# A change to a kernel

A Trainium2 kernel in Tile. Each change is traced through the code before it is run; then its result is given, and at the end why.

## The inputs

From the reference program:

~~~python
D_MODEL = 1024
BATCH = 1
SEQ = 1024
DEPTH = 1
DEC_BATCH = 1
DEC_SEQ = 1024
PAST_LEN = 128
D_CONV = D_MODEL
CONV_WIDTH = 3
GLA_HEADS = 4
GLA_DK = D_MODEL // 2
GLA_DV = D_MODEL
HEAD_K = GLA_DK // GLA_HEADS
HEAD_V = GLA_DV // GLA_HEADS
GATE_RANK = 16
GATE_TEMP = 16.0
CHUNK = 64
EPS = 1e-6
SPLIT_SIZES = (D_CONV, D_CONV, D_CONV, D_CONV,
               GLA_DK, GLA_DK, GLA_DV, GLA_DV,
               GATE_RANK, GATE_RANK,
               D_MODEL, D_MODEL)
N_IN = sum(SPLIT_SIZES)
kernel_name = 'hybrid_conv_gla_bidir_encoder'
_drawn_inputs = setup_inputs
def setup_inputs(seed: int = 0) -> dict:
    key = jax.random.key(seed)
    ks = jax.random.split(key, 24)
    f32 = jnp.float32
    nrm = lambda k, shape, s: jax.random.normal(k, shape, f32) * s
    return {
        'x_prompt': nrm(ks[0], (BATCH, SEQ, D_MODEL), 1.0),
        'x_sample': nrm(ks[1], (DEC_BATCH, DEC_SEQ, D_MODEL), 1.0),
        'c_prompt': nrm(ks[2], (BATCH, D_MODEL), 1.0),
        'c_sample': nrm(ks[3], (DEC_BATCH, D_MODEL), 1.0),
        'w_ada': nrm(ks[4], (DEPTH, D_MODEL, 3 * D_MODEL), 0.5 * D_MODEL ** -0.5),
        'b_ada': nrm(ks[5], (DEPTH, 3 * D_MODEL), 0.02),
        'norm_g': 1.0 + nrm(ks[6], (DEPTH, D_MODEL), 0.02),
        'w_in': nrm(ks[7], (DEPTH, D_MODEL, N_IN), D_MODEL ** -0.5),
        'conv_w': nrm(ks[8], (DEPTH, CONV_WIDTH, D_CONV), CONV_WIDTH ** -0.5),
        'conv_b': nrm(ks[9], (DEPTH, D_CONV), 0.02),
        'w_gate_f': nrm(ks[10], (DEPTH, GATE_RANK, GLA_DK), GATE_RANK ** -0.5),
        'b_gate_f': 1.0 + nrm(ks[11], (DEPTH, GLA_DK), 0.5),
        'w_gate_b': nrm(ks[12], (DEPTH, GATE_RANK, GLA_DK), GATE_RANK ** -0.5),
        'b_gate_b': 1.0 + nrm(ks[13], (DEPTH, GLA_DK), 0.5),
        'gla_norm_g': 1.0 + nrm(ks[14], (DEPTH, GLA_DV), 0.02),
        'w_a_out': nrm(ks[15], (DEPTH, D_CONV, D_MODEL), D_CONV ** -0.5),
        'w_b_out': nrm(ks[16], (DEPTH, GLA_DV, D_MODEL), GLA_DV ** -0.5),
        'w_out': nrm(ks[17], (DEPTH, D_MODEL, D_MODEL), D_MODEL ** -0.5),
        'final_norm_g': 1.0 + nrm(ks[18], (D_MODEL,), 0.02),
    }
def setup_inputs(seed=0):
    import zlib
    import numpy as np
    out = dict(_drawn_inputs(seed))
    spreads = {}
    factors = {'b_ada': 3.341,
     'norm_g': 7.175,
     'conv_b': 64.0,
     'w_gate_b': 28.408,
     'gla_norm_g': 64.0,
     'final_norm_g': 8.321,
     'w_gate_f': 8.0,
     'b_gate_f': 8.0,
     'b_gate_b': 8.0,
     'w_b_out': 2.79}
    for name, (base, spread) in spreads.items():
        noise = np.random.default_rng([zlib.crc32(name.encode()), seed]).standard_normal(out[name].shape)
        drawn = base * np.exp(spread * noise) if base else spread * noise
        out[name] = __import__('jax').numpy.asarray(drawn.astype(out[name].dtype))
    for name, factor in factors.items():
        out[name] = (out[name] * factor).astype(out[name].dtype)
    return out
~~~

## The kernel

This version passes the check below. Parts that the changes do not touch are left out, as marked.

~~~python
from contextlib import ExitStack
from itertools import chain
import numpy as np
import concourse.bass as bass
import concourse.tile as tile
from concourse import mybir
from concourse.masks import make_identity
from concourse._compat import with_exitstack
F32 = mybir.dt.float32
F32R = mybir.dt.float32r
U8 = mybir.dt.uint8
AF = mybir.ActivationFunctionType
ALU = mybir.AluOpType
P = 128
D = 1024
KT = D // P
L = 1024
TB = L // P
HALF = 512
NH = 4
DV = 256
RANK = 16
EPS = 1e-6
LEVELS = (1, 2, 4, 8, 16, 32, 64)
MASKED = (1, 2, 4, 8, 16)
DEEP = 41.0
W_AB, W_AC, W_AX, W_AZ, W_Q, W_K, W_V, W_BZ, W_MA, W_MB, W_A, W_B, W_ADA, W_GATE = (
    0, 8, 16, 24, 32, 36, 40, 48, 56, 64, 72, 80, 88, 104)
NTILES = 112
NBIG, NSMALL, NW, NRAW = 18, 6, 4, 6
AHEAD = 4, 6
LENGTHS = (8, 5, 3, 2.5, 4, 2, 2)
LENGTH = 8 + 7 * 5 + 2 * 3 + 4 * 2.5 + 4 * 4 + 2 * 2 + 2 * 2
B11, B21, B22, B12 = "11", "21", "22", "12"
QUADRANTS = {B11: (0, 0), B12: (0, 1), B21: (1, 0), B22: (1, 1)}
V_C, V_NG, V_CB, V_GG, V_CW, V_BF, V_BB, V_ADA = 0, 16, 24, 32, 40, 64, 68, 72
NVEC = 96
def sub_ap(t, off, dims):
    a = t[:, :] if len(t.shape) == 2 else t[:, :, :]
    return bass.AP(a.tensor, a.offset + off, [list(a.ap[0])] + [list(x) for x in dims])
@with_exitstack
def encoder_kernel(ctx, tc, x_p, x_s, x_t, weights, w_lr, w_gate, w_out, vectors, b_gate, final_norm_g, masks, y_p, y_s):
# ... lines 43 to 46 left out
    const = ctx.enter_context(tc.tile_pool(name="const", bufs=1))
    sb = ctx.enter_context(tc.tile_pool(name="sb", bufs=1))
    psd = ctx.enter_context(tc.tile_pool(name="psd", bufs=4, space=bass.MemoryType.PSUM))
    psl = ctx.enter_context(tc.tile_pool(name="psl", bufs=2, space=bass.MemoryType.PSUM))
    psm = ctx.enter_context(tc.tile_pool(name="psm", bufs=2, space=bass.MemoryType.PSUM))
    dram = ctx.enter_context(tc.tile_pool(name="dram", bufs=1, space=bass.MemoryType.DRAM))
    def big(name, dtype=F32, shape=(P, 2, L)):
        return sb.tile(list(shape), dtype, name=name, tag="big", bufs=NBIG)
    def small(name, dtype=F32, shape=(P, L)):
        return sb.tile(list(shape), dtype, name=name, tag="small", bufs=NSMALL)
    def dense_ps():
        return psd.tile([P, HALF], F32, name="ps")
    def level_ps():
        return psl.tile([P, HALF], F32, name="pl")
    def misc_ps():
        return psm.tile([P, HALF], F32, name="pm")
    ident = const.tile([P, P], F32, name="ident")
    make_identity(nc, ident)
    vecs = const.tile([P, NVEC], F32, name="vecs")
    mod = const.tile([P, KT, 2, 2], F32, name="mod")
    s1 = const.tile([P, KT, 2], F32, name="s1")
    nbg = const.tile([P, 8], F32, name="nbg")
    consts = const.tile([P, 8], F32, name="consts")
    mhalf, eps = consts[:, :4], consts[:, 4:5]
    nc.vector.memset(mhalf, -0.5)
    nc.vector.memset(eps, EPS)
    ones = const.tile([P, P], F32R, name="ones")
    nc.vector.tensor_scalar(out=ones, in0=ident, scalar1=0.0, scalar2=1.0, op0=ALU.mult, op1=ALU.add)
    sc = const.tile([P, 2, KT], F32, name="sc")
    mk = const.tile([P, len(MASKED), P], U8, name="mk")
    q_d, k_d, v_d, z_d, t_d = ([dram.tile([NH, P, 2, L], F32, name=f"{n}_d{s}") for s in range(2)] for n in "qkvzt")
    kept_d = dram.tile([36, 7, P, 2 * HALF], F32, name="kept_d")
    g_d = [dram.tile([2 * KT, P, L], F32, name=f"g_d{s}") for s in range(2)]
    m1_d = [dram.tile([KT, P, L], F32, name=f"m1_d{s}") for s in range(2)]
    ta_d = [dram.tile([KT, P, L], F32, name=f"ta_d{s}") for s in range(2)]
    ob_d = [dram.tile([KT, P, L], F32, name=f"ob_d{s}") for s in range(2)]
    mg_d = [dram.tile([P, KT, L], F32, name=f"mg_d{s}") for s in range(2)]
    r1_d = dram.tile([P, L], F32, name="r1_d")
    lr_d = [dram.tile([96, L], F32, name=f"lr_d{s}") for s in range(2)]
    gb_d = dram.tile([2, P, D], F32, name="gb_d")
    def staged(src, queue=lambda load: None):
        raw = sb.tile([P, HALF], F32, name="raw", tag="raw", bufs=NRAW)
        queue(nc.sync.dma_start(out=raw, in_=src))
        return raw
    def split(hi, lo, raw, engine):
        high = nc.scalar.copy(out=hi, in_=raw)
        engine.tensor_sub(out=lo, in0=raw, in1=hi.bitcast(F32))
        return high
    def load_w(i, w=None, **kw):
        with tc.high_priority(offset=30):
            parts = []
            raws = [staged(weights[i][:, half * HALF:(half + 1) * HALF], **kw) for half in range(2)]
            for half, raw in enumerate(raws):
                t = sb.tile([P, 2, 4, P], F32R, name="w", tag="w", bufs=NW) if w is None else w[:, half]
                split(t[:, 0], t[:, 1], raw.rearrange("p (k c) -> p k c", c=P), nc.vector)
                parts.append(t)
        return lambda k: (parts[k // 4][:, 0, k % 4, :], parts[k // 4][:, 1, k % 4, :])
    def product(out, terms, first=True, last=True):
        n = len(terms)
        for i, ((ahi, alo), (bhi, blo)) in enumerate(terms):
            nc.tensor.matmul(out, ahi, bhi, start=(first and i == 0), stop=False)
            nc.tensor.matmul(out, ahi, blo, start=False, stop=False)
            nc.tensor.matmul(out, alo, bhi, start=False, stop=(last and i == n - 1))
    def mm3(out, lhs, rhs, ks=range(KT), first=True, last=True):
        product(out, [(lhs(k), rhs(k)) for k in ks], first, last)
    class Moving:
        def __init__(self):
            self.hi, self.lo, self.th, self.tl = [None] * 4, [None] * 4, [None] * 4, [None] * 4
        def act(self, k, sl):
            return self.hi[k % 4][:, k // 4, sl], self.lo[k % 4][:, k // 4, sl]
        def operand(self, o, k):
            if o in QUADRANTS:
                kh, c = QUADRANTS[o]
                return self.act(k + 4 * kh, slice(c * HALF, (c + 1) * HALF))
            return self.th[k][:, o, :], self.tl[k][:, o, :]
        def sums(self, k, x):
            t = big("t", shape=(P, 4, HALF))
            b11, b12, b21, b22 = (x[:, r, c * HALF:(c + 1) * HALF] for r in range(2) for c in range(2))
            nc.vector.tensor_sub(out=t[:, 0, :], in0=b12, in1=b11)
            nc.vector.tensor_sub(out=t[:, 1, :], in0=b22, in1=t[:, 0, :])
            nc.vector.tensor_sub(out=t[:, 2, :], in0=b22, in1=b12)
            nc.vector.tensor_sub(out=t[:, 3, :], in0=b21, in1=t[:, 1, :])
            return t
        def sum_parts(self, k, t):
            self.th[k], self.tl[k] = big("th", F32R, (P, 4, HALF)), big("tl", F32R, (P, 4, HALF))
            for o in range(0, 4, 2):
                split(self.th[k][:, o:o + 2, :], self.tl[k][:, o:o + 2, :], t[:, o:o + 2, :], nc.vector)
        def quadrant_parts(self, k, x):
            self.hi[k], self.lo[k] = big("hi", F32R), big("lo", F32R)
            for r in range(2):
                split(self.hi[k][:, r, :], self.lo[k][:, r, :], x[:, r, :], nc.vector)
    def stationary(load, keep=None):
        def new():
            return sb.tile([P, 2, 4 * P], F32R, name="w", tag="w", bufs=NW)
        def kept(t, n):
            if keep is not None:
                nc.sync.dma_start(out=kept_d[keep, n], in_=t.bitcast(F32).rearrange("p a c -> p (a c)"))
            return [t[:, 0, :], t[:, 1, :]]
        def parts(a, n):
            t = new()
            split(t[:, 0, :], t[:, 1, :], a, nc.vector)
            return kept(t, n)
# ... lines 149 to 153 left out
        x = sb.tile([P, 4 * P], F32, name="s1", tag="s1", bufs=1)
# ... lines 155 to 160 left out
        yield parts(a11, 2)
        made = parts(a12, 3)
        nc.vector.tensor_sub(out=a12, in0=a12, in1=a11)
        yield made
        yield parts(a21, 4)
        yield parts(a22, 5)
        yield parts(a12, 6)
    def loaded(keep):
        yield None
        for n in range(7):
            if n % 2:
                t = []
                for i in range(2):
                    x = sb.tile([P, 4 * P], F32R, name="wk", tag="raw", bufs=NRAW)
                    nc.sync.dma_start(out=x.bitcast(F32), in_=kept_d[keep, n][:, i * HALF:(i + 1) * HALF])
                    t.append(x)
                yield t
            else:
                t = sb.tile([P, 2, 4 * P], F32R, name="w", tag="w", bufs=NW)
                nc.sync.dma_start(out=t.bitcast(F32).rearrange("p a c -> p (a c)"), in_=kept_d[keep, n])
                yield [t[:, 0, :], t[:, 1, :]]
    def fast(jobs, mv):
        P1, P5, P6, P2, P7, P4, P3 = range(7)
        moving = {P1: B11, P5: 0, P6: 1, P2: B21, P7: 2, P4: 3, P3: B22}
        steps = [(n - late, i) for n in range(len(jobs) + 1)
                 for i, late in ((P1, 0), (P5, 0), (P4, 1), (P6, 0), (P3, 1), (P2, 0), (P7, 0))
                 if 0 <= n - late < len(jobs)]
        ops = []
        def make():
            gens = [iter(())] * (len(jobs) + 1)
            def begin(n):
                if n < len(jobs):
                    gens[n] = jobs[n][0]()
                    next(gens[n])
            begin(0)
            for n, i in steps:
                if i == P6:
                    begin(n + 1)
                ops.append(next(gens[n]))
                yield
        maker = make()
        state = [{} for _ in jobs]
        for n, i in steps:
            load, place, there = jobs[n]
            while len(ops) < AHEAD[load.ready]:
                if next(maker, 0) == 0:
                    break
            job = state[n]
            first = i in (P1, P5, P2)
            if first:
                job[i] = level_ps() if i == P1 else dense_ps()
            ps = job[{P6: P1, P7: P1, P4: P1, P3: P5}.get(i, i)]
            whi, wlo = ops.pop(0)
            for k in range(4):
                (mhi, mlo), cs = mv.operand(moving[i], k), slice(k * P, (k + 1) * P)
                nc.tensor.matmul(ps, whi[:, cs], mhi, start=(first and k == 0), stop=False, skip_group_check=True)
                nc.tensor.matmul(ps, whi[:, cs], mlo, start=False, stop=False, skip_group_check=True)
                nc.tensor.matmul(ps, wlo[:, cs], mhi, start=False, stop=(k == 3), skip_group_check=True)
            if i in (P1, P6):
                job[i, "keep"] = sb.tile([P, HALF], F32, name="keep", tag="keep", bufs=3)
                nc.scalar.copy(out=job[i, "keep"], in_=ps)
            elif i == P5:
                if load.even:
                    nc.vector.tensor_copy(out=place(1, 1), in_=ps)
                else:
                    nc.scalar.copy(out=place(1, 1), in_=ps)
            elif i == P2:
                nc.vector.tensor_add(out=place(0, 0), in0=ps, in1=job[P1, "keep"])
                there(0, 0)
            elif i == P7:
                nc.vector.tensor_add(out=place(1, 1), in0=ps, in1=place(1, 1))
                there(1, 1)
            elif i == P4:
                nc.scalar.copy(out=place(1, 0), in_=ps)
                there(1, 0)
            elif i == P3:
                nc.vector.tensor_add(out=place(0, 1), in0=ps, in1=job[P6, "keep"])
                there(0, 1)
            yield
    def pair(i, j, place, there):
        done = [0, 0]
        def quarter(r, c):
            done[r] += 1
            if done[r] == 2:
                there(r)
        return Stationary(lambda n, kh: staged(weights[(i, j)[n]][:, kh * HALF:(kh + 1) * HALF])), place, quarter
    class Stationary:
        def __init__(self, load):
            self.load, self.keep, self.ready, self.even = load, None, False, False
        def __call__(self):
            return loaded(self.keep) if self.ready else stationary(self.load, self.keep)
    def value_tile(i, n, kh):
        raw = sb.tile([P, HALF], F32, name="raw", tag="raw", bufs=NRAW)
        nc.sync.dma_start(out=raw.rearrange("p (k c) -> p k c", c=P),
                          in_=weights[i + kh].rearrange("p (k c) -> p k c", c=2 * P)[:, :, n * P:(n + 1) * P])
        return raw
    def halves(i, use, act, w=None):
        w = w or load_w(i)
        for t in range(2):
            sl = slice(t * HALF, (t + 1) * HALF)
            ps = dense_ps()
            for ks in (range(KT // 2), range(KT // 2, KT)):
                mm3(ps, w, lambda k: act(k, sl), ks=ks, first=(ks[0] == 0), last=(ks[0] > 0))
                if ks[0]:
                    use(ps, sl)
                yield
    def group(items, act):
        ws = [load_w(i) for i, _ in items]
        pss = [[dense_ps(), dense_ps()] for _ in items]
        for k in range(KT):
            for w, ps in zip(ws, pss):
                for t in range(2):
                    mm3(ps[t], w, lambda k: act(k, slice(t * HALF, (t + 1) * HALF)), ks=[k], first=(k == 0), last=(k == KT - 1))
            yield
        for (_, use), ps in zip(items, pss):
            for t in range(2):
                use(ps[t], slice(t * HALF, (t + 1) * HALF))
    def run(steps):
        for _ in steps:
            pass
    def rms_scale(ss, n, width, name):
        r = sb.tile([P, n], F32, name=name, bufs=2)
        nc.gpsimd.tensor_scalar(out=r, in0=ss, scalar1=1.0 / width, scalar2=EPS,
                                op0=ALU.mult, op1=ALU.add)
        nc.gpsimd.tensor_tensor(out=r, in0=r, in1=mhalf[:, :n], op=ALU.pow)
        return r
    def over_features(parts, out, first=True, last=True):
        for i, x in enumerate(parts):
            for t in range(2):
                nc.tensor.matmul(out(t), ones if x.dtype == F32R else ones.bitcast(F32), x[:, t * HALF:(t + 1) * HALF],
                                 start=(first and i == 0), stop=(last and i == len(parts) - 1))
    def token_scale(sums, out, tmp):
        for t in range(2):
            y, m = out[:, t * HALF:(t + 1) * HALF], tmp[:, t * HALF:(t + 1) * HALF]
            nc.scalar.activation(out=y, in_=sums[t], func=AF.Abs_reciprocal_sqrt, scale=1.0 / D, bias=eps)
            nc.scalar.activation(out=m, in_=y, func=AF.Square, scale=1.0 / 32.0)
            nc.vector.scalar_tensor_tensor(out=m, in0=sums[t], scalar=D * EPS, in1=m, op0=ALU.add, op1=ALU.mult)
            nc.vector.scalar_tensor_tensor(out=y, in0=m, scalar=3.0, in1=y, op0=ALU.subtract, op1=ALU.mult)
    def scale(s, f, x, r):
        nc.vector.scalar_tensor_tensor(out=x, in0=x, scalar=s1[:, f, s:s + 1], in1=r, op0=ALU.mult, op1=ALU.mult)
    def shift(s, f, mv, x, sl):
        by = mod[:, f, 0, s:s + 1]
        hi, lo = mv.act(f, sl)
        nc.scalar.activation(out=hi, in_=x, func=AF.Identity, bias=by)
        nc.vector.scalar_tensor_tensor(out=lo, in0=x, scalar=by, in1=hi.bitcast(F32), op0=ALU.add, op1=ALU.subtract)
    order = []
    def after(later, sooner):
        tc.add_manual_dep(later.ins, sooner.ins.name, mybir.DependencyInfo(
            mybir.DependencyClass.NoSync, mybir.DependencyReason.DATA), reason="order")
    def queue(load):
        if order:
            after(load, order[-1])
        order.append(load)
    def ada(i):
        ps = misc_ps()
        for kg in range(2):
            raw = small("araw", shape=(P, 4, 2 * P))
            queue(nc.sync.dma_start(out=raw, in_=weights[i + kg].rearrange("p (k c) -> p k c", c=2 * P)))
            for k in range(4):
                nc.tensor.matmul(ps[:2, :2 * P], sc[:, :, 4 * kg + k], raw[:, k, :], start=(kg + k == 0), stop=(kg * k == 3))
        return ps[:2, :2 * P], raw[:2, 0, :]
    def start(mv):
        rows = small("rows", shape=(NVEC, P))
        queue(nc.sync.dma_start(out=rows, in_=vectors))
        vps = misc_ps()
        nc.tensor.transpose(out=vps[:, :NVEC], in_=rows, identity=ident[:NVEC, :NVEC])
        nc.vector.tensor_copy(out=vecs, in_=vps[:, :NVEC])
        nc.vector.tensor_scalar_mul(out=vecs[:, V_NG:V_NG + KT], in0=vecs[:, V_NG:V_NG + KT], scalar1=-0.5)
        nc.vector.tensor_scalar_mul(out=nbg, in0=vecs[:, V_BF:V_BF + 8], scalar1=-1.0 / 16.0)
        nc.scalar.activation(out=sc.rearrange("p s k -> p (s k)"), in_=vps[:, V_C:V_C + 16], func=AF.Sigmoid)
        nc.gpsimd.tensor_mul(out=sc.rearrange("p s k -> p (s k)"), in0=sc.rearrange("p s k -> p (s k)"),
                             in1=vecs[:, V_C:V_C + 16])
        nc.scalar.activation(out=consts[:, 5:6], in_=sc[:, 0, :1], func=AF.Abs_reciprocal_sqrt, bias=eps)
        xT = [big("xT") for _ in range(KT // 2)]
        sums = [level_ps(), level_ps()]
        def tokens(i):
            sq = big("sq")
            for b in range(2):
                queue(nc.sync.dma_start(out=xT[i][:, b, :], in_=x_t[0, i + 4 * b]))
                nc.scalar.activation(out=sq[:, b, :], in_=xT[i][:, b, :], func=AF.Square)
            last = i == KT // 2 - 1
            if not last:
                nc.vector.tensor_add(out=sq[:, 0, :], in0=sq[:, 0, :], in1=sq[:, 1, :])
            over_features([sq[:, b, :] for b in range(1 + last)], lambda t: sums[t], i == 0, last)
        def feature(f):
            ps, mrow = ada(W_ADA + 2 * f)
            yield
            nc.vector.tensor_copy(out=mrow, in_=ps)
            tp = misc_ps()
            for j in range(2):
                nc.tensor.matmul(tp[:, 2 * j:2 * j + 2], mrow[:, j * P:(j + 1) * P], ident[:2, :2], start=True, stop=True)
            nc.vector.tensor_tensor(out=mod[:, f], in0=tp[:, :4].rearrange("p (j s) -> p j s", s=2),
                                    in1=sub_ap(vecs, V_ADA + f, [[KT, 2], [0, 2]]), op=ALU.add)
            nc.vector.tensor_scalar(out=s1[:, f, :], in0=mod[:, f, 1, :], scalar1=1.0,
                                    scalar2=vecs[:, V_NG + f:V_NG + f + 1], op0=ALU.add, op1=ALU.mult)
            yield
        first = []
        def products(f, t):
            sl = slice(t * HALF, (t + 1) * HALF)
            for w, ps in zip(first, banks):
                mm3(ps[t], w, lambda k: mv.act(k, sl), ks=[f], first=(f == 0), last=(f == KT - 1))
        def weights_of(i):
            first.append(load_w((W_AC, W_AX, W_AZ)[i], w=big("wf", F32R, (P, 2, 2, 4, P)) if i == 2 else None, queue=queue))
        features = chain(*[feature(f) for f in range(KT)])
        next(features)
# ... lines 366 to 371 left out
        rr = small("rr")
        token_scale(sums, rr, small("tmp"))
        weights_of(1)
        next(features)
        weights_of(2)
        banks = [[dense_ps(), dense_ps()], [dense_ps(), dense_ps()], [level_ps(), level_ps()]]
        def halves_of(f):
            if f < 4:
                mv.hi[f], mv.lo[f] = big("hi", F32R), big("lo", F32R)
            for t in range(2):
                sl = slice(t * HALF, (t + 1) * HALF)
                x = xT[f % 4][:, f // 4, sl]
                scale(0, f, x, rr[:, sl])
                shift(0, f, mv, x, sl)
                yield
        run(halves_of(0))
        next(features)
        for f in range(KT):
            ahead = halves_of(f + 1) if f + 1 < KT else iter(())
            for t in range(2):
                products(f, t)
                next(ahead, None)
                next(features, None)
        def sums_of(k):
            for b in range(2):
                nc.scalar.activation(out=xT[k][:, b, :], in_=xT[k][:, b, :], func=AF.Identity,
                                     bias=mod[:, k + 4 * b, 0, 0:1])
            mv.sum_parts(k, mv.sums(k, xT[k]))
        return [[(b[t], slice(t * HALF, (t + 1) * HALF)) for t in range(2)] for b in banks], sums_of
    def gate_rows():
        acc = big("gacc")
        for k in range(KT):
            for t in range(2):
                sl = slice(t * HALF, (t + 1) * HALF)
                raw = staged(weights[W_GATE + k][:, sl])
                for seq in range(2):
                    out, by = acc[:, seq, sl], sc[:, seq, k:k + 1]
                    if k == 0:
                        nc.vector.tensor_scalar_mul(out=out, in0=raw, scalar1=by)
                    else:
                        nc.vector.scalar_tensor_tensor(out=out, in0=raw, scalar=by, in1=out, op0=ALU.mult, op1=ALU.add)
            yield
        bias = small("bias")
        nc.sync.dma_start(out=bias, in_=b_gate.broadcast_to([P, D]))
        yield
        for seq in range(2):
            parts = big("gp", F32R)
            split(parts[:, 0, :], parts[:, 1, :], acc[:, seq, :], nc.vector)
            sums = [misc_ps(), misc_ps()]
            over_features((parts[:, 0, :], parts[:, 1, :]), lambda t: sums[t])
            for t in range(2):
                sl = slice(t * HALF, (t + 1) * HALF)
                nc.vector.tensor_add(out=acc[:, seq, sl], in0=sums[t], in1=bias[:, sl])
            nc.scalar.dma_start(out=gb_d[seq], in_=acc[:, seq, :])
            yield
    def prepare():
        acc = small("acc")
        for i in range(KT):
            for t in range(2):
                sl = slice(t * HALF, (t + 1) * HALF)
                x = staged(x_t[1, i][:, sl])
                nc.scalar.activation(out=x if i else acc[:, sl], in_=x, func=AF.Square)
                if i:
                    nc.vector.tensor_add(out=acc[:, sl], in0=acc[:, sl], in1=x)
# ... lines 436 to 439 left out
        over_features(parts, lambda t: sums[t])
        token_scale(sums, acc, small("tmp"))
        nc.scalar.dma_start(out=r1_d, in_=acc)
        yield
    def refill(mv, src, scaled):
        rr = None
        if scaled:
            rr = small("rr")
            nc.sync.dma_start(out=rr, in_=r1_d)
        def load(k):
            x = big("x")
            nc.sync.dma_start(out=x, in_=src[k::4].rearrange("b p t -> p b t"))
            return x
        def prepared(k, x):
            if scaled:
                for b in range(2):
                    scale(1, k + 4 * b, x[:, b, :], rr)
                    nc.scalar.activation(out=x[:, b, :], in_=x[:, b, :], func=AF.Identity,
                                         bias=mod[:, k + 4 * b, 0, 1:2])
            return mv.sums(k, x)
        if not scaled:
            for k in range(4):
                x = load(k)
                yield
                mv.quadrant_parts(k, x)
                yield
            return
        for k in range(4):
            x = load(k)
            yield
            t = prepared(k, x)
            yield
            mv.quadrant_parts(k, x)
            yield
            mv.sum_parts(k, t)
            yield
    def projections(s, mv, started):
        def tile_of(kind, r=None):
            made = {}
            def place(r, c):
                sl = slice(c * HALF, (c + 1) * HALF)
                if kind == "big":
                    if "t" not in made:
                        made["t"] = big("pair")
                    return made["t"][:, r, sl]
                for i in range(2):
                    if i not in made:
                        made[i] = small("single")
                return made[i if r is None else r][:, sl]
            return place
        whole = slice(0, L)
        def taps(ct, pr):
            w = [vecs[:, V_CW + 8 * i + ct:V_CW + 8 * i + ct + 1] for i in range(3)]
            u = small("u")
            nc.scalar.activation(out=u, in_=pr, func=AF.Identity, scale=w[1], bias=vecs[:, V_CB + ct:V_CB + ct + 1])
            for i, src, dst in ((0, slice(0, L - 1), slice(1, L)), (2, slice(1, L), slice(0, L - 1))):
                nc.vector.scalar_tensor_tensor(out=u[:, dst], in0=pr[:, src], scalar=w[i], in1=u[:, dst],
                                               op0=ALU.mult, op1=ALU.add)
            return u
        def row(place, r):
            a = place(r, 0)
            return bass.AP(a.tensor, a.offset, [list(a.ap[0]), [1, L]])
        def silu(z, sg):
            nc.scalar.activation(out=sg, in_=z, func=AF.Sigmoid)
            nc.vector.tensor_mul(out=z, in0=z, in1=sg)
        def conv_jobs(ct):
            pc, px, pz, pb = tile_of("big"), tile_of("big"), tile_of("small"), tile_of("small")
            us = {}
            def x_there(r):
                nc.vector.tensor_mul(out=row(pc, r), in0=row(pc, r), in1=row(px, r))
                us[r] = taps(ct + r, row(pc, r))
            def z_there(r):
                silu(row(pz, r), row(px, r))
                nc.vector.tensor_mul(out=us[r], in0=us[r], in1=row(pz, r))
            def b_there(r):
                nc.vector.tensor_mul(out=us[r], in0=us[r], in1=row(pb, r))
                nc.scalar.dma_start(out=ta_d[s][ct + r], in_=us[r])
            return [pair(w + ct, w + ct + 1, p, there) for w, p, there in (
                (W_AC, pc, lambda r: None), (W_AX, px, x_there), (W_AZ, pz, z_there), (W_AB, pb, b_there))]
        def last_conv_jobs(ct):
            p1, p2 = tile_of("big"), tile_of("big")
            u, done = [], []
            def cx_there(r):
                done.append(r)
                if len(done) == 2:
                    nc.vector.tensor_mul(out=row(p1, 0), in0=row(p1, 0), in1=row(p1, 1))
                    u.append(taps(ct, row(p1, 0)))
            def zb(r):
                done.append(r)
                if r == 0:
                    silu(row(p2, 0), row(p1, 1))
                    nc.vector.tensor_mul(out=u[0], in0=u[0], in1=row(p2, 0))
                if len(done) == 4:
                    nc.vector.tensor_mul(out=u[0], in0=u[0], in1=row(p2, 1))
                    nc.scalar.dma_start(out=ta_d[s][ct], in_=u[0])
            return [pair(W_AC + ct, W_AX + ct, p1, cx_there), pair(W_AZ + ct, W_AB + ct, p2, zb)]
        def out_job(i, dst, gate=None):
            p = tile_of("small")
            def there(r):
                if gate == "silu":
                    silu(row(p, r), small("sg"))
                elif gate:
                    nc.scalar.activation(out=row(p, r), in_=row(p, r), func=AF.Sigmoid)
                nc.scalar.dma_start(out=dst[r], in_=row(p, r))
            load, place, quarter = pair(i, i + 1, p, there)
            if W_V <= i < W_BZ:
                load.load = lambda n, kh: value_tile(i, n, kh)
            return load, place, quarter
        jobs = []
        if started:
            first_conv(s, mv, started, taps, silu)
        for ct in range(1, 7, 2):
            jobs += conv_jobs(ct)
        jobs += last_conv_jobs(KT - 1)
        n_conv = len(jobs)
        for w, d in ((W_Q, q_d), (W_K, k_d)):
            jobs.append(out_job(w, [d[s][r, :, 0, :] for r in range(2)]))
        for g in range(NH):
            jobs.append(out_job(W_V + 2 * g, [v_d[s][g, :, r, :] for r in range(2)]))
            jobs.append(out_job(W_BZ + 2 * g, [z_d[s][g, :, r, :] for r in range(2)], "silu"))
        for f in range(0, KT, 2):
            jobs.append(out_job(W_MA + f, [g_d[s][f + r] for r in range(2)], "sigmoid"))
        for n, (load, _, _) in enumerate(jobs):
            load.keep, load.ready, load.even = n, s == 1, n >= n_conv
        if not started:
            run(low_ranks(s, mv))
            more = last_conv_jobs(0)
            jobs = more + jobs
            n_conv += len(more)
        steps = 7 * (len(jobs) - n_conv)
        side = chain(decays(s), gate_rows() if s else ())
        n_side = (1 + 6 * NH) + (KT + 1 + 2 if s else 0)
        owed = 0.0
        for n, _ in enumerate(fast(jobs, mv)):
            if n + 1 >= 7 * n_conv:
                owed += 1.02 * n_side / steps
                while owed >= 1.0:
                    owed -= 1.0
                    next(side, None)
        run(side)
    def first_conv(s, mv, started, taps, silu):
        banks, sums_of = started
        pr, zs = small("pr"), [small("z") for _ in range(2)]
        z, sg = zs
        for ps, sl in banks[0]:
            nc.scalar.copy(out=pr[:, sl], in_=ps)
        for ps, sl in banks[1]:
            nc.vector.tensor_mul(out=pr[:, sl], in0=ps, in1=pr[:, sl])
        for ps, sl in banks[2]:
            nc.scalar.copy(out=z[:, sl], in_=ps)
        pb = small("pb")
        more = chain(halves(W_AB, lambda ps, sl: nc.scalar.copy(out=pb[:, sl], in_=ps), mv.act), low_ranks(s, mv))
        next(more)
        for k in range(4):
            sums_of(k)
            next(more, None)
        run(more)
        u = taps(0, pr)
        silu(z, sg)
        nc.vector.tensor_mul(out=u, in0=u, in1=z)
        nc.vector.tensor_mul(out=u, in0=u, in1=pb)
        nc.scalar.dma_start(out=ta_d[s][0], in_=u)
        mf = small("mf", shape=(P, len(MASKED), P))
        nc.sync.dma_start(out=mf, in_=masks)
        nc.vector.tensor_copy(out=mk, in_=mf)
    def mixers(s, mv):
        def gates():
            for w, d in ((W_Q, q_d), (W_K, k_d)):
                for h in range(2, NH):
                    sg = small("sg")
                    yield from halves(w + h, lambda ps, sl: nc.scalar.copy(out=sg[:, sl], in_=ps), mv.act)
                    nc.scalar.dma_start(out=d[s][h, :, 0, :], in_=sg)
            def gate(i):
                sg = small("sg")
                def use(ps, sl):
                    nc.scalar.activation(out=sg[:, sl], in_=ps, func=AF.Sigmoid)
                    if sl.stop == L:
                        nc.scalar.dma_start(out=g_d[s][i], in_=sg)
                return use
# ... lines 619 to 622 left out
        def first_out():
            act = reload(ta_d[s])
            def gated(f):
                g = small("g")
                nc.sync.dma_start(out=g, in_=g_d[s][f])
                def use(ps, sl):
                    nc.vector.tensor_mul(out=g[:, sl], in0=ps, in1=g[:, sl])
                    if sl.stop == L:
                        nc.scalar.dma_start(out=m1_d[s][f], in_=g)
                return use
            yield from group([(W_A + f, gated(f)) for f in range(2)], act)
            scales = prepare() if s == 0 else iter(())
            for f in range(2, KT - 2):
                for _ in halves(W_A + f, gated(f), act):
# ... lines 637 to 639 left out
            yield from group([(W_A + f, gated(f)) for f in range(KT - 2, KT)], act)
        dense, each = chain(gates(), first_out()), (2 * KT + 4) * 4.0 / NH
        owed = 0.0
        for h in range(NH):
            for length in attention(s, h):
                owed += each * length / LENGTH
                while owed >= 1.0:
                    owed -= 1.0
                    next(dense, None)
        run(dense)
    def low_ranks(s, mv):
        raw = small("raw_lr", shape=(P, KT, 2 * RANK))
        nc.sync.dma_start(out=raw, in_=w_lr)
        w = sb.tile([P, KT, 4 * RANK], F32R, name="wlr", tag="w", bufs=NW)
        split(w[:, :, :2 * RANK], w[:, :, 2 * RANK:], raw, nc.vector)
        yield
        lr, lrs = small("lr", shape=(2 * RANK, L)), small("lrs", F32R, (96, L))
        for t in range(2):
            sl = slice(t * HALF, (t + 1) * HALF)
            ps = dense_ps()
            for k in range(KT):
                for i, h in enumerate(mv.act(k, sl)):
                    nc.tensor.matmul(ps[:4 * RANK], w[:, k, :], h, start=(k + i == 0), stop=(k * i == KT - 1))
            nc.scalar.copy(out=lr[:, sl], in_=ps[2 * RANK:4 * RANK])
            nc.vector.tensor_add(out=lr[:, sl], in0=ps[:2 * RANK], in1=lr[:, sl])
            nc.scalar.copy(out=lrs[:32, sl], in_=lr[:, sl])
            nc.vector.tensor_sub(out=lrs[32:64, sl], in0=lr[:, sl], in1=lrs.bitcast(F32)[:32, sl])
            nc.scalar.copy(out=lrs[64:96, sl], in_=lr[:, sl])
            yield
        nc.scalar.dma_start(out=lr_d[s], in_=lrs.bitcast(F32))
    def decays(s):
        wgs = small("wgs", F32R, (96, 2, NH * P))
        lrs = small("lrs", F32R, (96, L))
        tmp = big("tmp", shape=(P, 2, 2, NH * P))
        wraw = tmp[:96, 0]
        nc.sync.dma_start(out=lrs.bitcast(F32), in_=lr_d[s])
        nc.sync.dma_start(out=wraw, in_=w_gate)
        nc.vector.tensor_copy(out=wgs, in_=wraw)
        nc.vector.tensor_sub(out=wraw[64:96], in0=wraw[64:96], in1=wgs.bitcast(F32)[64:96])
        nc.vector.tensor_copy(out=wgs[64:96], in_=wraw[64:96])
        yield
        for h in range(NH):
            t1, t2 = big("t1"), big("t2")
            t3 = [small("t3") for _ in range(2)]
            for slot, d in ((1, 0), (0, 1)):
                i = 4 * d + h
                for t in range(2):
                    sl = slice(t * HALF, (t + 1) * HALF)
                    z = misc_ps()
                    nc.tensor.matmul(z, wgs[:, d, h * P:(h + 1) * P], lrs[:, sl], start=True, stop=True)
                    nc.scalar.activation(out=t1[:, slot, sl], in_=z, func=AF.Abs, bias=vecs[:, V_BF + i:V_BF + i + 1])
                    nc.scalar.activation(out=t2[:, slot, sl], in_=z, func=AF.Relu, scale=-1.0 / 16.0, bias=nbg[:, i:i + 1])
                yield
            nc.scalar.activation(out=t1, in_=t1, func=AF.Exp, scale=-1.0)
            yield
            nc.scalar.activation(out=t1, in_=t1, func=AF.Ln, bias=1.0)
            nc.vector.scalar_tensor_tensor(out=t2, in0=t1, scalar=1.0 / 16.0, in1=t2, op0=ALU.mult, op1=ALU.add)
            yield
            nc.scalar.activation(out=t1, in_=t2, func=AF.Exp, scale=-1.0)
            for slot in range(2):
                nc.vector.tensor_scalar_max(out=t3[slot], in0=t1[:, slot, :], scalar1=float(np.exp(-DEEP)))
            yield
            for slot in range(2):
                nc.scalar.activation(out=t3[slot], in_=t3[slot], func=AF.Ln)
                nc.vector.scalar_tensor_tensor(out=t3[slot], in0=t2[:, slot, :], scalar=DEEP, in1=t3[slot],
                                               op0=ALU.min, op1=ALU.add)
                nc.vector.scalar_tensor_tensor(out=t1[:, slot, :], in0=t3[slot], scalar=1.0, in1=t1[:, slot, :],
                                               op0=ALU.subtract, op1=ALU.mult, reverse0=True)
            nc.scalar.dma_start(out=t_d[s][h], in_=t1)
            yield
    def attention(s, h):
        n_own, n_level, n_keys, n_states, n_out, n_scale, n_turn = LENGTHS
        T, qk = big("T"), big("qk")
        nc.sync.dma_start(out=T, in_=t_d[s][h])
        qs, kr = qk[:, 0, :], qk[:, 1, :]
        nc.sync.dma_start(out=qs, in_=q_d[s][h, :, 0, :])
        nc.sync.dma_start(out=kr, in_=k_d[s][h, :, 0, :])
        nc.scalar.mul(out=qs, in_=qs, mul=float(P) ** -0.5)
        Q, K = big("Q"), big("K")
        AT = small("AT", shape=(P, TB, P))
        nc.vector.tensor_mul(out=Q, in0=T, in1=qs.unsqueeze(1).broadcast_to([P, 2, L]))
        def level_products(km, qm):
            for g in range(2):
                pl = level_ps()
                for j in range(4):
                    c = 4 * g + j
                    nc.tensor.matmul(pl[:, j * P:(j + 1) * P], km[:, c * P:(c + 1) * P], qm(c), start=True, stop=True)
                yield slice(4 * g, 4 * g + 4), pl.rearrange("p (c t) -> p c t", t=P)
        nc.vector.tensor_mul(out=K[:, 0, :], in0=qs, in1=kr)
        for b in range(2):
            nc.vector.tensor_mul(out=sub_ap(K, L + b, [[2, HALF]]), in0=sub_ap(Q, b * (L + 1), [[2, HALF]]),
                                 in1=sub_ap(qk, L + 1 - b, [[2, HALF]]))
        X = big("Xh", F32R), big("Xl", F32R)
        split(*X, K, nc.vector)
        nc.scalar.copy(out=K[:, 0, :], in_=kr)
        nc.vector.tensor_copy(out=K[:, 1, :], in_=kr)
        yield n_own
        def own_products(j):
            pls = [level_ps(), level_ps()]
            over_features([x[:, j, :] for x in X], lambda t: pls[t])
            for g in range(2):
                yield slice(4 * g, 4 * g + 4), pls[g].rearrange("p (c t) -> p c t", t=P)
        for cs, pl in own_products(0):
            nc.scalar.copy(out=AT[:, cs, :], in_=pl)
        for i, B in enumerate(LEVELS):
            n = L // (2 * B)
            if B == 1:
                products = own_products(1)
            else:
                km = small("km")
                nc.scalar.copy(out=sub_ap(km, 0, [[2 * B, n], [B, 2], [1, B]]),
                               in_=sub_ap(K, 0, [[2 * B, n], [L + B, 2], [1, B]]))
                products = level_products(km, lambda c: sub_ap(Q, c * P, [[2 * B, P // (2 * B)], [L + B, 2], [1, B]]))
            for cs, pl in products:
                if B in MASKED:
                    nc.vector.copy_predicated(out=AT[:, cs, :], mask=mk[:, i:i + 1, :].broadcast_to([P, 4, P]), data=pl)
                else:
                    for a in range(0, P, 2 * B):
                        lo_, hi_ = slice(a, a + B), slice(a + B, a + 2 * B)
# ... lines 759 to 768 left out
        vT, sz = big("vT"), big("sz")
        nc.sync.dma_start(out=vT, in_=v_d[s][h])
        nc.sync.dma_start(out=sz, in_=z_d[s][h])
        V = big("Vh", F32R, (P, TB, DV)), big("Vl", F32R, (P, TB, DV))
        for g in range(TB // 2):
            tp = misc_ps()
            for b in range(2):
                for j in range(2):
                    nc.tensor.transpose(out=tp[:, (2 * b + j) * P:(2 * b + j + 1) * P],
                                        in_=vT[:, j, (2 * g + b) * P:(2 * g + b + 1) * P], identity=ident)
            gs = slice(2 * g, 2 * g + 2)
            split(V[0][:, gs, :], V[1][:, gs, :], tp.rearrange("p (b v) -> p b v", v=DV), nc.vector)
        Td = sb.tile([P, 2, TB], F32, name="Td", bufs=2)
# ... lines 782 to 788 left out
        for d in (1, 0):
            kts[d] = big("kt", F32R, (P, 2, TB, P))
            for j0 in (0, 4):
# ... lines 792 to 794 left out
                for j, c in enumerate(part):
                    nc.tensor.transpose(out=tp[:, j * P:(j + 1) * P], in_=K[:, d, c * P:(c + 1) * P], identity=ident)
                split(kts[d][:, 0, j0:j0 + m, :], kts[d][:, 1, j0:j0 + m, :],
                      tp[:, :m * P].rearrange("p (j t) -> p j t", t=P), nc.vector)
                yield n_keys / 2
        st = small("st", shape=(P, 4, DV))
        def states(d, out):
            prev = None
            for j0 in range(0, TB - 1, 2):
# ... lines 804 to 808 left out
                for j, c in enumerate(pair):
                    new = st[:, 2 * d + (j0 + j) % 2, :]
                    kv = ps[:, j * DV:(j + 1) * DV]
                    if prev is None:
                        nc.vector.tensor_copy(out=new, in_=kv)
                    else:
                        nc.vector.scalar_tensor_tensor(out=new, in0=prev, scalar=Td[:, 1 - d, c:c + 1], in1=kv,
                                                       op0=ALU.mult, op1=ALU.add)
                    prev = new
                    hi, lo = out(c + 1 - 2 * d)
                    split(hi, lo, new, nc.vector)
                yield
        SB = big("SBh", F32R, (P, TB, DV)), big("SBl", F32R, (P, TB, DV))
        for _ in states(1, lambda c: (SB[0][:, c, :], SB[1][:, c, :])):
            yield n_states
        SF = big("SF", F32R, (P, 4, 2, DV))
        forward = states(0, lambda c: (SF[:, c % 4, 0, :], SF[:, c % 4, 1, :]))
        for c in range(TB):
# ... lines 827 to 829 left out
            if c % 4 == 0:
                ot = small("ot", shape=(P, 4, DV))
                ss = sb.tile([P, 4], F32, name="oss", bufs=2)
            b = c % 4
# ... lines 834 to 840 left out
            product(o, terms)
            nc.scalar.activation(out=ot[:, b, :], in_=o, func=AF.Square, accum_out=ss[:, b:b + 1])
            nc.scalar.copy(out=ot[:, b, :], in_=o)
            if b != 3:
# ... lines 845 to 851 left out
            for j in range(2):
                i = 2 * h + j
                tp = misc_ps()
                for b in range(4):
                    nc.tensor.transpose(out=tp[:, b * P:(b + 1) * P], in_=ot[:, b, j * P:(j + 1) * P], identity=ident)
                nc.vector.scalar_tensor_tensor(out=sz[:, j, sl], in0=tp, scalar=vecs[:, V_GG + i:V_GG + i + 1],
                                               in1=sz[:, j, sl], op0=ALU.mult, op1=ALU.mult)
                if half:
                    nc.scalar.dma_start(out=ob_d[s][i], in_=sz[:, j, :])
    def reload(src, tiles=None, ks=range(KT)):
        tiles = [None] * KT if tiles is None else tiles
        for k in ks:
            b = big("b", F32R)
            for t in range(2):
                sl = slice(t * HALF, (t + 1) * HALF)
                split(b[:, 0, sl], b[:, 1, sl], staged(src[k][:, sl]), nc.vector)
            tiles[k] = b
        return lambda k, sl: (tiles[k][:, 0, sl], tiles[k][:, 1, sl])
    def merge(s, fill):
        early, late = range(KT - 2), range(KT - 2, KT)
        tiles = [None] * KT
        act = reload(ob_d[s], tiles, early)
        def gated(f):
            g, m1 = small("g"), small("m1")
            nc.sync.dma_start(out=g, in_=g_d[s][KT + f])
            nc.sync.dma_start(out=m1, in_=m1_d[s][f])
            def use(ps, sl):
                nc.vector.tensor_mul(out=g[:, sl], in0=ps, in1=g[:, sl])
                nc.vector.tensor_add(out=g[:, sl], in0=m1[:, sl], in1=g[:, sl])
            return g, use
# ... lines 882 to 892 left out
        for f in range(2, KT):
            g, use = gated(f)
            run(group([(W_B + f, use)], act) if f == KT - 1 else halves(W_B + f, use, act))
            nc.scalar.dma_start(out=mg_d[s][:, f, :], in_=g)
            for _ in range(2):
                next(fill, None)
    def final(mv):
# ... lines 900 to 904 left out
        for s in range(2):
            for tb in range(TB):
                ts = slice(tb * P, (tb + 1) * P)
                mg = big("mg", F32R, (P, 2, KT, P))
                for ks in (slice(0, 4), slice(4, KT)):
                    raw = sb.tile([P, HALF], F32, name="raw", tag="raw", bufs=NRAW).rearrange("p (k t) -> p k t", t=P)
# ... lines 911 to 917 left out
                ss = sb.tile([P, 4], F32, name="ss", bufs=2)
# ... lines 919 to 929 left out
                r = sb.tile([P, 1], F32, name="rs", bufs=2)
# ... lines 931 to 951 left out
_OUTS = [((1, L, D), "float32"), ((1, L, D), "float32")]
def _masks():
    i = np.arange(P)
    out = np.zeros((P, len(MASKED), P), np.float32)
    for n, b in enumerate(MASKED):
        blk = i // b
        out[:, n, :] = (blk[:, None] // 2 == blk[None, :] // 2) & (blk[:, None] != blk[None, :])
    return out
# ... lines 960 to 962 left out
    def tiles(w, k=KT):
        nk, nc = D // (k * P), w.shape[1] * k // D
        return w.reshape(nk, k, P, nc, D // k).transpose(3, 0, 2, 1, 4).reshape(nk * nc, P, D)
# ... lines 966 to 973 left out
    w_gate = np.zeros((96, 2, NH * P), w_in.dtype)
# ... lines 975 to 983 left out
def kernel(**inputs):
# ... lines 985 to 988 left out
    for name, a in _layout(**inputs).items():
        a = np.ascontiguousarray(a)
        arrays[f"in_{name}_dram"] = a
        args.append(nc.dram_tensor(f"in_{name}_dram", a.shape, mybir.dt.from_np(a.dtype), kind="ExternalInput").ap())
    for i, (shape, dtype) in enumerate(_OUTS):
        dt = mybir.dt.from_np(np.dtype(dtype))
        args.append(nc.dram_tensor(f"out_{i}_dram", shape, dt, kind="ExternalOutput").ap())
# ... lines 996 to 1000 left out
~~~

## The check

Each version is built for the chip and then run in the instruction-level simulator with its race detector on. The run must end, and the outputs must be finite and agree with the reference within bounds. A version can fail by a data race, a semaphore race, a deadlock, NaN or inf, wrong values, a read of memory that it has not written, or a refusal by the build. The simulator fills memory that was never written with NaN and refuses most reads of bytes that still belong to an earlier tile. Tile gives a tile its slot at its first write; tiles of one tag take their slots in the order in which the code first writes them, while other ready work may be reordered; a deadlock over slots is found when the kernel is built.

## Change 1, to the kernel above

~~~diff
--- before.py
+++ after.py
@@ -82,6 +82,7 @@
     ob_d = [dram.tile([KT, P, L], F32, name=f"ob_d{s}") for s in range(2)]
     mg_d = [dram.tile([P, KT, L], F32, name=f"mg_d{s}") for s in range(2)]
     r1_d = dram.tile([P, L], F32, name="r1_d")
+    wg_d = dram.tile([96, 2, NH * P], F32, name="wg_d")
     lr_d = [dram.tile([96, L], F32, name=f"lr_d{s}") for s in range(2)]
     gb_d = dram.tile([2, P, D], F32, name="gb_d")
     def staged(src, queue=lambda load: None):
@@ -474,7 +475,7 @@
             mv.sum_parts(k, t)
             yield
     def projections(s, mv, started):
-        def tile_of(kind, r=None):
+        def tile_of(kind):
             made = {}
             def place(r, c):
                 sl = slice(c * HALF, (c + 1) * HALF)
@@ -482,10 +483,9 @@
                     if "t" not in made:
                         made["t"] = big("pair")
                     return made["t"][:, r, sl]
-                for i in range(2):
-                    if i not in made:
-                        made[i] = small("single")
-                return made[i if r is None else r][:, sl]
+                if r not in made:
+                    made[r] = small("single")
+                return made[r][:, sl]
             return place
         whole = slice(0, L)
         def taps(ct, pr):
@@ -568,7 +568,7 @@
             n_conv += len(more)
         steps = 7 * (len(jobs) - n_conv)
         side = chain(decays(s), gate_rows() if s else ())
-        n_side = (1 + 6 * NH) + (KT + 1 + 2 if s else 0)
+        n_side = (1 + 8 * NH) + (KT + 1 + 2 if s else 0)
         owed = 0.0
         for n, _ in enumerate(fast(jobs, mv)):
             if n + 1 >= 7 * n_conv:
@@ -668,25 +668,28 @@
             yield
         nc.scalar.dma_start(out=lr_d[s], in_=lrs.bitcast(F32))
     def decays(s):
-        wgs = small("wgs", F32R, (96, 2, NH * P))
-        lrs = small("lrs", F32R, (96, L))
-        tmp = big("tmp", shape=(P, 2, 2, NH * P))
-        wraw = tmp[:96, 0]
-        nc.sync.dma_start(out=lrs.bitcast(F32), in_=lr_d[s])
-        nc.sync.dma_start(out=wraw, in_=w_gate)
-        nc.vector.tensor_copy(out=wgs, in_=wraw)
-        nc.vector.tensor_sub(out=wraw[64:96], in0=wraw[64:96], in1=wgs.bitcast(F32)[64:96])
-        nc.vector.tensor_copy(out=wgs[64:96], in_=wraw[64:96])
+        if s == 0:
+            wgs = small("wgs", F32R, (96, 2, NH * P))
+            tmp = big("tmp", shape=(P, 2, 2, NH * P))
+            wraw = tmp[:96, 0]
+            nc.sync.dma_start(out=wraw, in_=w_gate)
+            nc.vector.tensor_copy(out=wgs, in_=wraw)
+            nc.vector.tensor_sub(out=wraw[64:96], in0=wraw[64:96], in1=wgs.bitcast(F32)[64:96])
+            nc.vector.tensor_copy(out=wgs[64:96], in_=wraw[64:96])
+            nc.scalar.dma_start(out=wg_d, in_=wgs.bitcast(F32))
         yield
         for h in range(NH):
+            wg, lrs = small("wg", F32R, (96, 2, P)), small("lrs", F32R, (96, L))
+            nc.sync.dma_start(out=wg.bitcast(F32), in_=wg_d[:, :, h * P:(h + 1) * P])
+            nc.sync.dma_start(out=lrs.bitcast(F32), in_=lr_d[s])
+            yield
             t1, t2 = big("t1"), big("t2")
-            t3 = [small("t3") for _ in range(2)]
             for slot, d in ((1, 0), (0, 1)):
                 i = 4 * d + h
                 for t in range(2):
                     sl = slice(t * HALF, (t + 1) * HALF)
                     z = misc_ps()
-                    nc.tensor.matmul(z, wgs[:, d, h * P:(h + 1) * P], lrs[:, sl], start=True, stop=True)
+                    nc.tensor.matmul(z, wg[:, d, :], lrs[:, sl], start=True, stop=True)
                     nc.scalar.activation(out=t1[:, slot, sl], in_=z, func=AF.Abs, bias=vecs[:, V_BF + i:V_BF + i + 1])
                     nc.scalar.activation(out=t2[:, slot, sl], in_=z, func=AF.Relu, scale=-1.0 / 16.0, bias=nbg[:, i:i + 1])
                 yield
@@ -697,13 +700,12 @@
             yield
             nc.scalar.activation(out=t1, in_=t2, func=AF.Exp, scale=-1.0)
             for slot in range(2):
-                nc.vector.tensor_scalar_max(out=t3[slot], in0=t1[:, slot, :], scalar1=float(np.exp(-DEEP)))
-            yield
-            for slot in range(2):
-                nc.scalar.activation(out=t3[slot], in_=t3[slot], func=AF.Ln)
-                nc.vector.scalar_tensor_tensor(out=t3[slot], in0=t2[:, slot, :], scalar=DEEP, in1=t3[slot],
-                                               op0=ALU.min, op1=ALU.add)
-                nc.vector.scalar_tensor_tensor(out=t1[:, slot, :], in0=t3[slot], scalar=1.0, in1=t1[:, slot, :],
+                t3 = small("t3")
+                nc.vector.tensor_scalar_max(out=t3, in0=t1[:, slot, :], scalar1=float(np.exp(-DEEP)))
+                yield
+                nc.scalar.activation(out=t3, in_=t3, func=AF.Ln)
+                nc.vector.scalar_tensor_tensor(out=t3, in0=t2[:, slot, :], scalar=DEEP, in1=t3, op0=ALU.min, op1=ALU.add)
+                nc.vector.scalar_tensor_tensor(out=t1[:, slot, :], in0=t3, scalar=1.0, in1=t1[:, slot, :],
                                                op0=ALU.subtract, op1=ALU.mult, reverse0=True)
             nc.scalar.dma_start(out=t_d[s][h], in_=t1)
             yield
~~~

### Trace

1. Hunks in order.
 - `wg_d`: new DRAM tile [96, 2, 512] F32.
 - `tile_of`: the parameter `r` goes; a "single" is created only when row r is first asked for (tag small, 6 slots).
 - `n_side`: 1 + 6·NH becomes 1 + 8·NH.
 - `decays` head: `wgs` and `tmp` are built only for s == 0 and stored to `wg_d`. Each head loads `wg` (96, 2, P) and `lrs` (96, L), both tag small, and yields. The matmul reads `wg[:, d, :]`.
 - `decays` tail: one `t3` per slot, with the yield inside the slot loop.

2. `tile_of` callers. The printed calls are `tile_of("big")` and `tile_of("small")`, and none passes r. Does any reader ask for a row before it is written? Per job the writes are P5 `place(1, 1)`, P2 `place(0, 0)`, P7 `place(1, 1)`, then late P4 `place(1, 0)` and P3 `place(0, 1)`. `there(r)` fires when `done[r] == 2`, so both halves of row r are written before `row(p, r)` reads them. Row 1 is complete after P4 and row 0 after P3. `row` takes `place(r, 0)`, which is offset 0 of a (P, L) tile with dims [1, L], still inside one tile.

3. Do slots move because of the lazy creation? A slot is given at the first write. Before, both tiles were made at P5, but row 1 was first written at P5 and row 0 at P2. Now the creation order matches the write order, which is unchanged. At P4(n-1) the live singles are rows 0 and 1 of n-1 and row 1 of n, three in all, plus one `sg` when the gate is "silu".

4. Yields of `decays`, by hand: one before the loop. Per head: loads 1, the two (slot, d) trips 2, Exp 1, Ln 1, t3 slots 2, end 1, total 8. Hence 1 + 32 = 33, which agrees with `n_side`. For s = 1 it is 44 with the 11 of `gate_rows`. There are 14 output jobs, so `steps` = 98, and the rates are 0.343 and 0.458 per step. From index 7·n_conv − 1 there are 99 steps, giving 33.99 and 45.3, so the side work ends inside the loop; `run(side)` covers any rest. The counts affect pacing only.

5. The faster pace moves the first side step. For s = 0, n_conv = 14 and counting starts at index 97. The step list has 5 entries for n = 0 and 7 for each later n, so index 96 is P1(14), 97 P5(14), 98 P4(13), 99 P6(14), 100 P3(13), 101 P2(14). Formerly owed reached 1.0 at index 100 (4 × 0.26). Now it does at index 99 (3 × 0.343), before P3(13). Does `tmp` then meet a full "big" tag?

6. Big holders at index 99: hi, lo, th, tl for four k make 16; `p1` and `p2` of `last_conv_jobs(7)` are both live, total 18 = NBIG. So the write of `tmp` must wait. `p1` and `p2` are let go by `zb(0)` at index 100: `silu(row(p2, 0), row(p1, 1))`, the multiplies into `u[0]`, and the DMA. Those need no new big or small: `u` exists since `cx_there`, and P3(13) accumulates into the bank already held by `job[P5]` and adds `job[P6, "keep"]`, already written.

7. Could a later tile of another tag be needed first? After `tmp` come `wgs` (small) and then row 0 of job 14 at P2, index 101. Row 0 waits for `wgs`, `wgs` for the DMA into `tmp`, `tmp` for P3(13). P3(13)'s weights come from tags w and raw and precede P2(14)'s in code order. The "keep" tag holds P6(13), P1(14), P6(14), which is 3 of 3, and P6(13) goes at P3(13). The chain points one way and ends at P3(13), so there is a short stall and no cycle.

8. Next big tiles for s = 0: the second side step falls at index 102 (loads), the third at 105 (`t1`, `t2`). They need 16 + 2 = 18, with `tmp` free after its last reader `nc.vector.tensor_copy(out=wgs[64:96], in_=wraw[64:96])`. `wgs` needs one small beside `u` and row 1 of job 14, which fits. For s = 1 no `tmp` exists, the first side step only yields, and `wg` comes at index 115, after P3(15) at 114. `t1` and `t2` follow the release of that pair.

9. Small tag inside a head. Held by `wg` and `lrs`: 2; singles: 3; `sg`: 1; total 6 = NSMALL. A leftover `t3` of the previous head could make it 7. Its release needs only `Ln` and two vector ops on existing tiles, so `sg` waits and then proceeds. Reverse case: `t3` is the next small while singles are live. `wg` and `lrs` of that head are already read by earlier matmuls, so at most three singles and one `sg` stand against it, leaving room. The former code kept `wgs` and `lrs` for all heads and two `t3`, so demand drops.

10. Crosswise: `wg` and `lrs` of head h+1 are released by matmuls whose `z` banks are emptied into `t1` and `t2` of h+1. These wait for head h's `t1` and `t2`, released after head h's second `t3`. That `t3` is first written before `wg` of h+1, so it is ahead in the small order. No loop.

11. Does `wg_d` hold the right bytes before each read? The writer is `nc.scalar.dma_start(out=wg_d, in_=wgs.bitcast(F32))`, after the full `tensor_copy` and the rewrite of rows 64:96. All 96 × 2 × 512 elements are written. The reader is `wg_d[:, :, h * P:(h + 1) * P]`, of shape [96, 2, 128], for h = 0 columns 0:128, for h = 3 columns 384:512. The two are on different queues; the Trainium skill's DMA page says a DMA reading what another wrote needs a wait on the first one's completion semaphore. Both go through the tracked DRAM tile `wg_d`, as `lr_d` does, so the wait is generated. For s = 1 the same bytes persist with bufs=1, and nothing else writes them.

12. Operands. The old lhsT was `wgs[:, d, h*P:(h+1)*P]`; the new one is `wg[:, d, :]`, the same 96 × 128 values already rounded to F32R before the store. A DMA into an F32R tile through `bitcast(F32)` keeps source and destination dtypes equal, so no cast on sync. `lrs` is reloaded per head from `lr_d[s]`, written by `low_ranks`, which `first_conv` or `run(low_ranks(s, mv))` finishes earlier. Partitions 96:128 are never read.

13. Tail arithmetic. Slot 0 rewrites `t1[:, 0, :]` before slot 1's `tensor_scalar_max` reads `t1[:, 1, :]`, a disjoint row. `t2` is only read. Each formula matches the former one. The store of `t1` follows both slots. `wgs` is unbound when s = 1, but only the s == 0 block names it.

14. Weighing. Space is unchanged, since `wg` fits a 4 KiB small slot, and PSUM use is the same. The riskiest new access is the `wg` load from `wg_d` on sync after a scalar-queue store, closed by the tracked tile in step 11. The riskiest order is `tmp` against 18 full bigs, closed by `zb(0)` needing no new slot. The forecast is that the version passes, with residual risk in slot ordering.

Verdict before the run: it passes the check (chance of passing: 88 in 100).

### Result

The version passed the check. It also gave the right result on a Trainium2 chip.

## Why change 1 passed

A near version deadlocked:

~~~text
DeadlockException: Deadlock detected!
Tile lrs_3421 (needed by I-3423, InstDMACopy from kernel.py::686) is waiting for a slot of tag 'raw' of pool 'sb' (bufs=6); all of that tag's slots are held by lrs_3420, raw_3288, raw_3290, raw_3354, raw_3356, wg_3418.
If the tiles on a line above must be live at the same time, raise bufs= for their tag or give some of them another tag.
  line 1000, in kernel: with tile.TileContext(nc) as tc:
~~~

From that version to this one:

~~~diff
--- before.py
+++ after.py
@@ -680,9 +680,7 @@
         yield
         for h in range(NH):
-            wg = sb.tile([96, 2, P], F32R, name="wg", tag="raw", bufs=NRAW)
+            wg, lrs = small("wg", F32R, (96, 2, P)), small("lrs", F32R, (96, L))
             nc.sync.dma_start(out=wg.bitcast(F32), in_=wg_d[:, :, h * P:(h + 1) * P])
-            lrs = [sb.tile([96, HALF], F32R, name="lrs", tag="raw", bufs=NRAW) for _ in range(2)]
-            for t in range(2):
-                nc.sync.dma_start(out=lrs[t].bitcast(F32), in_=lr_d[s][:, t * HALF:(t + 1) * HALF])
+            nc.sync.dma_start(out=lrs.bitcast(F32), in_=lr_d[s])
             yield
             t1, t2 = big("t1"), big("t2")
@@ -692,5 +690,5 @@
                     sl = slice(t * HALF, (t + 1) * HALF)
                     z = misc_ps()
-                    nc.tensor.matmul(z, wg[:, d, :], lrs[t], start=True, stop=True)
+                    nc.tensor.matmul(z, wg[:, d, :], lrs[:, sl], start=True, stop=True)
                     nc.scalar.activation(out=t1[:, slot, sl], in_=z, func=AF.Abs, bias=vecs[:, V_BF + i:V_BF + i + 1])
                     nc.scalar.activation(out=t2[:, slot, sl], in_=z, func=AF.Relu, scale=-1.0 / 16.0, bias=nbg[:, i:i + 1])
~~~

The easiest place to break was where each head's `wg` and `lrs` get their slots. Here both are `small(...)`. That tag has `NSMALL` = 6 slots, and the step count gives at most three live singles, one `sg`, `wg` and `lrs`: 6. A `t3` left from the previous head needs only its `Ln` and two vector instructions to go, so it can delay but not block.

The near version put `wg` and two half-width `lrs` tiles under `tag="raw"`, also 6 slots. Its message lists four `raw` tiles, `wg_3418` and `lrs_3420` as holders, while `lrs_3421` waits: 4 + 3 = 7. The four are likely weight tiles that `stationary` loads ahead, whose last reads stand later in the code. The message does not name which later instruction closes the cycle.

The moved tiles leave `raw` to the weight stream. The deciding rule, that a tile waits while all slots of its tag are held, comes from the message.

The new DRAM path also holds: `nc.scalar.dma_start(out=wg_d, in_=wgs.bitcast(F32))` fills the tile that each head reads, and the tracked tile supplies the completion wait that the Trainium skill's DMA page requires.

The trace in hindsight. The forecast was right. Step 9 decided it, by counting small slots: 2 + 3 + 1 = 6. Steps 6, 7 and 10 closed the other slot orders. Two figures are false. Step 4 gives "33.99", but 99 × 1.02 × 33 / 98 is 34.00. Step 5 gives 7 entries "for each later n", but the last n, `len(jobs)`, has only the two late ones, P4 and P3. Neither alters a conclusion. Its other counts hold on recount: index 99 for the first side step at s = 0, 18 live bigs there, 45.3 for s = 1. The passing build settles the doubts about `tmp` and the shared small tag. The chip run supports the `wg_d` path. The trace did not look at what the same tiles would do under `raw`, which the change does not use. Step 7's statement that the weights of P3(13) come from the tags w and raw rests partly on left-out lines of `stationary`, where `a12` is defined.

To carry over. When a change moves per-iteration loads into side work interleaved with a prefetching stream, count, at each side step, the live tiles of the tag they use, and check that, where they hold all its slots, some holder can be released without a later tile of that tag.
